# A change to a kernel

A Trainium2 kernel in raw Bass. Each change is traced through the code before it is run; then its result is given, and at the end why.

## The inputs

From the reference program:

~~~python
D_MODEL = 1024
BATCH = 1
SEQ = 256
DEPTH = 1
DEC_BATCH = 8
DEC_SEQ = 8
PAST_LEN = 2048
PAGE_SIZE = 128
CHUNK = 128
A_GROUPS = 8
A_GROUP_DIM = D_MODEL // 8
A_WIDTH = A_GROUPS * A_GROUP_DIM
POOL_WINDOWS = (2, 4, 8, 16)
POOL_GROUPS = len(POOL_WINDOWS)
POOL_GROUP_DIM = D_MODEL // 8
POOL_WIDTH = POOL_GROUPS * POOL_GROUP_DIM
POOL_HIST = max(POOL_WINDOWS) - 1
MEM_LEN = 256
MEM_HEADS = 4
MEM_HEAD_DIM = D_MODEL // 8
MEM_WIDTH = MEM_HEADS * MEM_HEAD_DIM
N_BRANCHES = 3
OFF_P = 2 * A_WIDTH
OFF_Q = OFF_P + POOL_WIDTH
OFF_G = OFF_Q + MEM_WIDTH
C_IN = OFF_G + N_BRANCHES * D_MODEL
N_EXPERTS = 32
TOP_K = 4
D_FF = D_MODEL
SWIGLU_LIMIT = 7.0
SWIGLU_ALPHA = 1.702
EXPERT_BLOCK = 128
LN_EPS = 1e-5
DN_ALPHA = (2 * DEPTH) ** 0.25
DN_BETA = (8 * DEPTH) ** -0.25
kernel_name = 'gated_hybrid_chunkmlp_pool_memattn_moe'
~~~

The reference program's inputs, by name, type and shape:

~~~text
x_prompt: float32 [1, 256, 1024]
x_sample: float32 [8, 8, 1024]
state_pool: float32 [1, 8, 15, 512]
cache_mem_k: float32 [1, 8, 256, 4, 128]
cache_mem_v: float32 [1, 8, 256, 4, 128]
mem_prompt: float32 [1, 256, 1024]
w_in: float32 [1, 1024, 6144]
b_in: float32 [1, 6144]
ln_v_g: float32 [1, 1024]
ln_v_b: float32 [1, 1024]
w_s: float32 [1, 8, 128, 128]
b_s: float32 [1, 8, 128]
w_a_out: float32 [1, 1024, 1024]
w_pool: float32 [1, 4, 128, 128]
ls_pool: float32 [1, 512]
w_b_out: float32 [1, 512, 1024]
w_mk: float32 [1, 1024, 512]
w_mv: float32 [1, 1024, 512]
w_m_out: float32 [1, 512, 1024]
w_o: float32 [1, 1024, 1024]
ln1_g: float32 [1, 1024]
ln1_b: float32 [1, 1024]
w_r: float32 [1, 1024, 32]
b_r: float32 [1, 32]
w1: float32 [1, 32, 1024, 2048]
b1: float32 [1, 32, 2048]
w2: float32 [1, 32, 1024, 1024]
b2: float32 [1, 32, 1024]
ln2_g: float32 [1, 1024]
ln2_b: float32 [1, 1024]
~~~

## The kernel

This version passes the check below. Parts that the changes do not touch are left out, as marked.

~~~python
from contextlib import ExitStack
import concourse.bass as bass
from concourse import mybir
F32 = mybir.dt.float32
F32R = mybir.dt.float32r
BF16 = mybir.dt.bfloat16
I32 = mybir.dt.int32
ALU = mybir.AluOpType
ACT = mybir.ActivationFunctionType
AX = mybir.AxisListType
# ... lines 11 to 16 stand in the diff
GA = 8
HEADS, MEM = 4, 256
PG, HIST = 4, 15
WINDOWS = [2, 4, 8, 16]
NE, TOPK = 32, 4
CAP = 64
PASSES = T // CAP
SCALE = float(P) ** -0.5
# ... lines 25 to 33 left out
TILE_ORDER = (2, 0, 1)
# ... lines 35 to 76 left out
def build(nc, a, o):
    ctx = ExitStack()
    with ctx:
        def sem(name):
            return ctx.enter_context(nc.semaphore(name))
# ... lines 82 to 87 left out
        def at(name, shape, off, dt=F32):
            return nc.alloc_sbuf_tensor_at(name, shape, dt, offset=off)
# ... lines 90 to 108 left out
        yacc = at("yacc", [P, 3, D], rX)
# ... lines 110 to 121 left out
        rD = region(10240)
# ... lines 123 to 128 left out
        bvb = at("bvb", [P, 2, D], rE)
# ... lines 130 to 136 left out
        b2x = at("b2x", [3 * NE, D], rE + 8192)
        x_hi = at("x_hi", [P, 3, D], rE, F32R)
        ln2 = at("ln2", [P, 2, D], rE + 12288)
        b2s = at("b2s", [3 * NE, D], rE + 20480, BF16)
        rF = region(10240)
        qT = at("qT", [P, HEADS, T], rF)
# ... lines 143 to 148 stand in the diff
        Pp = at("Pp", [P, HEADS, 2, MEM], rG)
        pout = at("pout", [P, PG * P], rG)
        ln1 = at("ln1", [P, 2, D], rG)
        gm, sg, lin = (at(n, [P, 512], rG + 2048 * i) for i, n in enumerate(("gm", "sg", "lin")))
# ... lines 153 to 161 left out
        act_s = at("act_s", [P, 512], rJ + 4096)
        actT = at("actT", [P, 4, 2, CAP], rJ + 6144)
        pickT = at("pickT", [P, T], rJ + 8192)
# ... lines 165 to 173 left out
        ident = small("ident", [P, P])
# ... lines 175 to 194 left out
        wr = small("wr", [P, KD, NE])
        brb = small("brb", [P, NE])
        mx = small("mx", [P, 10])
        nmx = small("nmx", [P, 10])
# ... lines 199 to 204 stand in the diff
        lg = small("lg", [P, 3, NE])
        top8 = small("top8", [P, 3, 8])
        gt = at("gt", [P, 3, NE], rH)
        eq = at("eq", [P, 3, NE], rH + 384)
# ... lines 209 to 218 left out
        ps = ctx.enter_context(nc.psum_tensor("ps", [P, 8, 512], F32))
        slot_full = [sem(f"slot_full{i}") for i in range(HR)]
        big_full = [sem(f"big_full{i}") for i in range(BIGS)]
        spare_full = sem("spare_full")
        slot_free = sem("slot_free")
        bank_full = [sem(f"bank_full{i}") for i in range(8)]
        bank_free = [sem(f"bank_free{i}") for i in range(8)]
        x_in = [sem(f"x_in{tt}") for tt in range(3)]
        bias_in, vparam_in, const_in, ws_in, hist_in, ln_in, b1_in, b2_in = (sem(n) for n in (
            "bias_in", "vparam_in", "const_in", "ws_in", "hist_in", "ln_in", "b1_in", "b2_in"))
        cv_out, mkv_out, pout_out, hist_out, y_out = (sem(n) for n in (
            "cv_out", "mkv_out", "pout_out", "hist_out", "y_out"))
        consts, ops_pool, ops_dve = sem("consts"), sem("ops_pool"), sem("ops_dve")
        first_low = sem("first_low")
        w_high, w_low, x_high, mem_high, a_high, a_low, o_high, yb_high, h_high, h_low = (sem(n) for n in (
            "w_high", "w_low", "x_high", "mem_high", "a_high", "a_low", "o_high", "yb_high", "h_high", "h_low"))
        gb1_in, ones_ready, wr_ready, rt_bias = (sem(n) for n in ("gb1_in", "ones_ready", "wr_ready", "rt_bias"))
        v_norm, wsT_ready, a_ready = (sem(n) for n in ("v_norm", "wsT_ready", "a_ready"))
# ... lines 237 to 243 stand in the diff
            "lg_ready", "ge_ready", "mask_ready", "ebias_ready", "npass_ready"))
        slots_moved, pick_ready, sel_ready, pickg_ready, pickT_turned, pickT_ready = (sem(n) for n in (
            "slots_moved", "pick_ready", "sel_ready", "pickg_ready", "pickT_turned", "pickT_ready"))
        x_halved, x_split, rows_done, rows_copied = (sem(n) for n in (
            "x_halved", "x_split", "rows_done", "rows_copied"))
        xg_done, xg_ready, up_done, gm_ready, lin_ready = (sem(n) for n in (
            "xg_done", "xg_ready", "up_done", "gm_ready", "lin_ready"))
        sg_ready, act_ready, act_turned, actT_ready = (sem(n) for n in (
            "sg_ready", "act_ready", "act_turned", "actT_ready"))
        last_done, last_added = sem("last_done"), sem("last_added")
        y_done, y_left_out, y_right_out, part_done, part_added = (sem(n) for n in (
            "y_done", "y_left_out", "y_right_out", "part_done", "part_added"))
        def bank(*key):
            return ps[:, TILES[key] % 8, :]
# ... lines 258 to 287 left out
        BIAS = {k: v // P for k, v in OFF.items()}
        LS_COL = 48
        def source(kind, i):
# ... lines 291 to 299 left out
            w = {"mk": "w_mk", "mv": "w_mv", "wa": "w_a_out", "wo": "w_o"}[kind]
            return wcols(a[w], 256 * i)
        block = ctx.enter_context(nc.Block())
        def gate_used(n):
# ... lines 304 to 311 stand in the diff
            link(nc.vector.scalar_tensor_tensor(out=v, in0=v, scalar=mv[r, tt, 0:1], in1=g[r, c],
                                                op0=ALU.subtract, op1=ALU.mult))
            return nc.vector.scalar_tensor_tensor(out=v, in0=v, scalar=rstd[r, tt:tt + 1], in1=b[r, c],
                                                  op0=ALU.mult, op1=ALU.add)
        def turned(copy, tt, h):
            m = ROWS[tt]
            copy(x1T[:, 4 * h:4 * h + 4, P * tt:P * tt + m],
                 bank("x1T", tt, h)[:, 0:4 * m].rearrange("p (k t) -> p k t", k=4)).then_inc(*frees("x1T", tt, h))
        @block.sync
        def _(sp):
            slots = list(SLOTS)
            for m in range(2):
                sp.dma_start(x[:, m, :], a["x_prompt"][P * m:P * m + P, :]).then_inc(x_in[m], 16)
            sp.dma_start(x[0:64, 2, :], a["x_sample"]).then_inc(x_in[2], 16)
            for n, key in enumerate(slots):
                if n >= HR:
                    sp.wait_ge(*full(*last_use(*slots[n - HR])))
# ... lines 329 to 331 left out
                if n == 2:
                    for i, row in enumerate((a["ln_v_g"], a["ln_v_b"])):
                        sp.dma_start(bvb[:, i, :], rows(row)).then_inc(vparam_in, 16)
                elif n == HR - 1:
                    sp.dma_start(wsr[:, :, :], a["w_s"].rearrange("g t s -> t g s")).then_inc(ws_in, 16)
                    sp.dma_start(bsb[:, :, :].rearrange("p g t -> p (g t)"),
                                 rows(a["b_s"].rearrange("g t -> (g t)"))).then_inc(const_in, 16)
                    sp.dma_start(wpool[:, :, :], a["w_pool"].rearrange("g c d -> c g d")).then_inc(const_in, 16)
                    sp.dma_start(wr[:, :, :].rearrange("p (j k) e -> p j k e", k=2),
                                 a["w_r"].rearrange("(j p k) e -> p j k e", p=P, k=2)).then_inc(const_in, 16)
                    sp.dma_start(brb[:, :], rows(a["b_r"])).then_inc(const_in, 16)
            def load(e, par, j):
# ... lines 344 to 349 left out
                dst, full_sem = big[:, n, :], big_full[n]
                if par and j == BIGS - 1:
                    dst, full_sem = spare[:, :], spare_full
                sp.dma_start(dst, src).then_inc(full_sem, 16)
            def last(q, e, par):
                sp.wait_ge(y_done, q * NE + e - 1)
                load(bass.ds(e, 1), par, BIGS - 1)
            def others(q, e, par):
                before = q * NE + e - 1
                for j in range(BIGS - 1):
                    if j == W1_BIGS - 1:
                        sp.wait_ge(up_done, before + 1)
                    else:
                        sp.wait_ge(slot_free, before * FREED + (j if j < W1_BIGS else j - 1) + 1)
                    load(bass.ds(e, 1), par, j)
            sp.wait_ge(*full(*last_use("wm", 1)))
            for j in range(2):
                load(slice(0, 1), 0, j)
            sp.wait_ge(*full(*last_use("wo", 0)))
            load(slice(0, 1), 0, 2)
            sp.wait_ge(ebias_ready, 1)
            load(slice(1, 2), 1, BIGS - 1)
            sp.wait_ge(*full(*last_use("wo", 2)))
            load(slice(0, 1), 0, 3)
            sp.wait_ge(*full(*last_use("wo", 3)))
# ... lines 375 to 386 left out
            sp.wait_ge(npass_ready, 1)
            passes = sp.value_load(npass[0:1, 0:1], min_val=1, max_val=PASSES)
            with sp.If(passes > 1):
                with sp.Fori(1, passes) as q:
                    with sp.Fori(1, PAIRS + 1) as i:
# ... lines 392 to 404 stand in the diff
            def link(ins):
                n[0] += 1
                ins.then_inc(ops_pool, 1)
                pool.wait_ge(ops_pool, n[0])
            def select(out, op, fill, base, pattern, mult):
                return pool.affine_select(out=out, in_=out, compare_op=op, fill=fill, base=base,
                                          pattern=pattern, channel_multiplier=mult)
            link(pool.memset(ident[:, :], 0.0))
            select(ident[:, :], ALU.not_equal, 1.0, 0, [[-1, P]], 1).then_inc(consts, 1)
# ... lines 414 to 436 left out
            def lows(*keys):
                for key in keys:
                    pool.wait_ge(w_high, SPLITS.index(key) + 1)
# ... lines 440 to 445 left out
            pool.tensor_tensor(channels(ring_lo[:, 0, :], 1), channels(ring[:, 0, :], 1),
                               channels(w_hi[:, 0, :], 1).bitcast(F32), ALU.subtract).then_inc(w_low, 1)
# ... lines 448 to 458 left out
            for m in range(2):
                pool.wait_ge(*copied("mv", m))
            pool.dma_start(o["mv"].rearrange("(m p) c -> p m c", m=2), mvp[:, :, :]).then_inc(mkv_out, 16)
# ... lines 462 to 475 left out
            for i, w in enumerate(("ln1_g", "ln1_b", "ln2_g", "ln2_b")):
                pool.dma_start((ln1, ln2)[i // 2][:, i % 2, :], rows(a[w])).then_inc(ln_in, 16)
# ... lines 478 to 484 left out
            def right_half(nth, buf, tt, g, b):
                r, c = slice(0, ROWS[tt]), slice(HALF, D)
                pool.wait_ge(right_normal, nth)
                link(pool.tensor_tensor(buf[r, tt, c], buf[r, tt, c], g[r, c], ALU.mult))
                return pool.tensor_tensor(buf[r, tt, c], buf[r, tt, c], b[r, c], ALU.add)
            pool.wait_ge(x_halved, 1)
# ... lines 491 to 498 stand in the diff
            pool.wait_ge(hist_out, 16)
        @block.scalar
        def _(act):
# ... lines 502 to 504 left out
            act.activation(stats[:, 0, 0, :], ident[:, 0:6], ACT.Gelu_apprx_tanh)
            def high(*key):
                i = SPLITS.index(key)
# ... lines 508 to 510 left out
                act.copy(w_hi[:, i % 2, :], slot(*key)).then_inc(w_high, 1)
            def high_after(*key):
                high(*SPLITS[SPLITS.index(key) + 2])
            for k in range(KD):
                act.wait_ge(*full("xT", k))
                act.copy(xT_hi[:, k, :], bank("xT", k)[:, 0:T]).then_inc(x_high, 1)
            act.wait_ge(w_high, 1)
            high("v", 1)
            def root(nth, tt):
                r = slice(0, ROWS[tt])
                act.wait_ge(var_ready, nth)
                act.activation(rstd[r, tt:tt + 1], rstd[r, tt:tt + 1], ACT.Sqrt).then_inc(std_ready, 1)
            def normal_right(nth, buf, tt, done):
                r = slice(0, ROWS[tt])
                act.wait_ge(rstd_ready, nth)
                act.activation(buf[r, tt, HALF:D], buf[r, tt, HALF:D], ACT.Identity, bias=shift[r, tt:tt + 1],
                               scale=rstd[r, tt:tt + 1]).then_inc(done, 1)
            act.wait_ge(*copied("bias", 0))
            for c in range(KD):
                act.wait_ge(*full("v", c))
                act.activation(vT[:, c, :], bank("v", c)[:, 0:T], ACT.Gelu_apprx_tanh,
                               bias=bT[:, BIAS["v"] + c:BIAS["v"] + c + 1]).then_inc(*frees("v", c))
                if c % 2:
                    high_after("v", c // 2)
            for c in range(KD):
                act.wait_ge(*full("u", c))
                act.activation(uT[:, c, :], bank("u", c)[:, 0:T], ACT.Gelu_apprx_tanh,
                               bias=bT[:, BIAS["u"] + c:BIAS["u"] + c + 1]).then_inc(*frees("u", c))
# ... lines 539 to 552 left out
            for g in range(GA):
                act.wait_ge(a_ready, g + 1)
                act.copy(aT_hi[:, g, :], uT[:, g, :]).then_inc(a_high, 1)
# ... lines 556 to 558 left out
            for i in range(2):
                act.wait_ge(*full("mkp", i))
                act.copy(mkp[:, i, :], bank("mkp", i)).then_inc(*frees("mkp", i))
            for h in range(HEADS):
                act.wait_ge(*full("q", h))
                act.activation(qT[:, h, :], bank("q", h)[:, 0:T], ACT.Identity,
                               bias=bT[:, BIAS["q"] + h:BIAS["q"] + h + 1]).then_inc(*frees("q", h))
                if h % 2:
                    high_after("q", h // 2)
            for g in range(PG):
                act.wait_ge(*full("p", g))
                act.activation(pcur[:, g, :], bank("p", g)[:, 0:T], ACT.Identity,
                               bias=bT[:, BIAS["p"] + g:BIAS["p"] + g + 1]).then_inc(*frees("p", g))
            for h in range(HEADS):
                act.wait_ge(sm_max, h + 1)
                for lt in range(2):
                    j = 2 * h + lt
                    ins = act.activation(Pp[:, h, lt, :], bank("sc", h)[:, lt * MEM:(lt + 1) * MEM], ACT.Exp,
                                         bias=nmx[:, j:j + 1], scale=SCALE, accum_out=ssum[:, j:j + 1])
                ins.then_inc(*frees("sc", h))
            for hp in range(2):
# ... lines 580 to 584 left out
                act.activation(Ps[:, hp, :], bank("ss", hp)[:, 0:MEM], ACT.Exp, bias=nmx[:, 8 + hp:9 + hp],
                               scale=SCALE, accum_out=ssum[:, 8 + hp:9 + hp]).then_inc(*frees("ss", hp))
            for kind, h in (("pt", 0), ("pt", 1), ("o", 0), ("pt", 2), ("o", 1), ("pt", 3), ("o", 2), ("o", 3)):
# ... lines 588 to 591 left out
                else:
                    act.copy(oT_hi[:, h, 0:SEQ], bank("o", h)[:, 0:SEQ]).then_inc(o_high, 1)
            act.wait_ge(*full("sv", 0))
            act.copy(sov[:, 0, :], bank("sv", 0)).then_inc(*frees("sv", 0))
            for i in range(2):
                high_after("p", i)
            def gate(kind, c, n):
# ... lines 599 to 601 left out
                act.activation(gbuf[:, n % 4, :], bank(kind, c)[:, 0:T], ACT.Sigmoid,
                               bias=bT[:, BIAS[kind] + c:BIAS[kind] + c + 1]).then_inc(*frees(kind, c))
# ... lines 604 to 608 left out
            for g in range(PG):
                act.wait_ge(*full("yb", g))
                act.activation(ybT_hi[:, g, :], bank("yb", g)[:, 0:T], ACT.Copy,
                               scale=bT[:, LS_COL + g:LS_COL + g + 1]).then_inc(yb_high, 1)
            for gk, wk, first in (("gB", "wb", KD), ("gM", "wm", 2 * KD)):
                for i in range(2):
# ... lines 615 to 618 left out
                    if wk == "wm":
                        for c in range(4 * i, 4 * i + 4):
                            act.wait_ge(h_added, KD + c + 1)
                            act.copy(hT_hi[:, c, :], hT[:, c, :]).then_inc(h_high, 1)
# ... lines 623 to 625 left out
            def halve(tt):
                r = slice(0, ROWS[tt])
                act.wait_ge(x1_left, TILE_ORDER.index(tt) + 1)
                act.wait_ge(x1_right, TILE_ORDER.index(tt) + 1)
                act.copy(x_hi[r, tt, :], x[r, tt, :]).then_inc(x_halved, 1)
# ... lines 631 to 644 left out
            def rows_gathered(g, h):
                act.wait_ge(rows_done, 2 * g + h + 1)
                act.copy(xrow[:, HALF * h:HALF * h + HALF], ps[:, XG + h, :]).then_inc(rows_copied, 1)
            def gathered(g, h):
                act.wait_ge(xg_done, 2 * g + h + 1)
                for k in range(4 * h, 4 * h + 4):
                    ins = act.activation(xg[:, k, :, :].rearrange("p e c -> p (e c)"),
                                         ps[:, XG + h, P * (k % 4):P * (k % 4) + P], ACT.Identity,
                                         bias=gb1[:, 1, k:k + 1], scale=gb1[:, 0, k:k + 1])
                ins.then_inc(xg_ready, 1)
            def pair(q, i):
                for par in range(2):
                    e = (q * NE + 2 * i) + par
# ... lines 658 to 668 stand in the diff
            for h in range(2):
                rows_gathered(0, h)
            for h in range(2):
# ... lines 672 to 677 stand in the diff
            act.wait_ge(npass_ready, 1)
            passes = act.value_load(npass[0:1, 0:1], min_val=1, max_val=PASSES)
            with act.If(passes > 1):
                with act.Fori(1, passes) as q:
                    for h in range(2):
                        rows_gathered(q * (PAIRS + 1), h)
                    for h in range(2):
# ... lines 685 to 695 stand in the diff
            def link(ins):
                n[0] += 1
                ins.then_inc(ops_dve, 1)
                dve.wait_ge(ops_dve, n[0])
            def moments(tt, parts, nth):
                r = slice(0, ROWS[tt])
                link(dve.bn_aggr(mv[r, tt, :], stats[r, tt, 0:parts, :].rearrange("p c s -> p (c s)")))
                dve.tensor_scalar(rstd[r, tt:tt + 1], mv[r, tt, 1:2], EPS, None, ALU.add).then_inc(var_ready, 1)
            def normal_left(tt):
                v = x[0:ROWS[tt], tt, 0:HALF]
                return dve.tensor_scalar(v, v, mv[0:ROWS[tt], tt, 0:1], rstd[0:ROWS[tt], tt:tt + 1],
                                         ALU.subtract, ALU.mult)
            def inverse(tt, nth):
                r = slice(0, ROWS[tt])
                dve.wait_ge(std_ready, nth)
                link(dve.reciprocal(rstd[r, tt:tt + 1], rstd[r, tt:tt + 1]))
                dve.tensor_scalar(shift[r, tt:tt + 1], mv[r, tt, 0:1], rstd[r, tt:tt + 1], -1.0,
                                  ALU.mult, ALU.mult).then_inc(rstd_ready, 1)
# ... lines 714 to 725 left out
            dve.tensor_tensor(channels(ring_lo[:, 0, :], 0), channels(ring[:, 0, :], 0),
                              channels(w_hi[:, 0, :], 0).bitcast(F32), ALU.subtract).then_inc(first_low, 1)
            dve.wait_ge(*full("bias", 0))
            dve.tensor_copy(bT[:, :], bank("bias", 0)[:, 0:52]).then_inc(*frees("bias", 0))
# ... lines 730 to 757 left out
            for nth, tt in enumerate(TILE_ORDER):
                inverse(tt, 1 + nth)
                norm_half(link, vn, tt, 0, bvb[:, 0, :], bvb[:, 1, :])
                norm_half(link, vn, tt, 1, bvb[:, 0, :], bvb[:, 1, :]).then_inc(v_norm, 1)
# ... lines 762 to 765 left out
            for i in range(4):
                dve.wait_ge(mem_high, i + 1)
                two = slice(2 * i, 2 * i + 2)
                dve.tensor_tensor(memT_lo[:, two, :], bank("mem", i).rearrange("p (k m) -> p k m", k=2),
                                  memT_hi[:, two, :].bitcast(F32), ALU.subtract).then_inc(*frees("mem", i))
            dve.wait_ge(*full("bd", 0))
            dve.tensor_tensor(bd[:, :, :], bank("bd", 0)[0:64, :].rearrange("p (g t) -> p g t", g=GA),
                              bdmask[:, :, :].rearrange("p b t -> p (b t)").unsqueeze(1)
                              .broadcast_to([NB * LS, GA, NB * LS]), ALU.mult).then_inc(*frees("bd", 0))
# ... lines 775 to 779 left out
            for g in range(GA):
# ... lines 781 to 793 left out
                dve.tensor_tensor(uT[:, g, :], uT[:, g, :], tmp, ALU.mult).then_inc(a_ready, 1)
# ... lines 795 to 797 left out
            for i in range(2):
                dve.wait_ge(*full("mv", i))
                dve.tensor_copy(mvp[:, :, 256 * i:256 * i + 256], bank("mv", i).rearrange("p (m n) -> p m n", m=2))\
                   .then_inc(*frees("mv", i))
            link(dve.memset(qmask[:, :, :], 0.0))
            def row_max(j, w, scores):
                link(dve.tensor_reduce(mx[:, j:j + w], scores, AX.X, ALU.max))
                dve.tensor_scalar(nmx[:, j:j + w], mx[:, j:j + w], -SCALE, None, ALU.mult).then_inc(sm_max, 1)
# ... lines 806 to 820 left out
            def o_lower(h):
                dve.wait_ge(o_high, h + 1)
                dve.tensor_tensor(oT_lo[:, h, 0:SEQ], bank("o", h)[:, 0:SEQ], oT_hi[:, h, 0:SEQ].bitcast(F32),
                                  ALU.subtract).then_inc(*frees("o", h))
# ... lines 825 to 932 left out
            for g, w in (("gB", "wb"), ("gM", "wm")):
# ... lines 934 to 936 left out
                for c in range(KD):
# ... lines 938 to 942 left out
                    dve.tensor_tensor(hT[:, c, :], hT[:, c, :], gbuf[:, c % 4, :], ALU.add).then_inc(h_added, 1)
# ... lines 944 to 946 left out
            dve.wait_ge(ln_in, 64)
            dve.wait_ge(*full("rb", 0))
            dve.tensor_tensor(brb[:, :], bank("rb", 0)[:, 0:NE], brb[:, :], ALU.add).then_inc(*frees("rb", 0))
            for s, tt in TOKEN_ORDER:
# ... lines 951 to 963 left out
                if s + n_slots == 4:
                    nth = TILE_ORDER.index(tt)
# ... lines 966 to 973 left out
            for tt in TILE_ORDER:
                r = slice(0, ROWS[tt])
                if tt < 2:
                    dve.wait_ge(x_halved, TILE_ORDER.index(tt) + 1)
# ... lines 978 to 980 left out
                dve.tensor_tensor(lg[r, tt, :], bank("rt", tt)[r, 0:NE], brb[r, :], ALU.add).then_inc(*frees("rt", tt))
# ... lines 982 to 995 left out
            dve.tensor_tensor(mask[:, :, :], gt[:, :, :], eq[:, :, :], ALU.add).then_inc(mask_ready, 1)
# ... lines 997 to 1016 left out
                dve.tensor_copy(sel[:, par, :], selcol[:, bass.ds(e, 1)].broadcast_to([3 * NE, CAP]))\
                   .then_inc(sel_ready, 1)
            def right_output(e, par):
# ... lines 1020 to 1030 stand in the diff
                picks(i + 1)
                for par in range(2):
                    for tt in range(3):
                        r = slice(0, ROWS[tt])
                        ins = dve.tensor_scalar(pickg[r, tt, par, :], slotj[r, :],
                                                slotv[r, tt, bass.ds(2 * i + par, 1)],
                                                gates[r, tt, bass.ds(2 * i + par, 1)], ALU.is_equal, ALU.mult)
# ... lines 1038 to 1049 stand in the diff
                for par in range(2):
                    e = 2 * n + par
                    dve.wait_ge(up_done, e + 1)
                    dve.tensor_scalar(gm[:, :], ps[:, GB, :], SW_LIMIT, None, ALU.min).then_inc(gm_ready, 1)
                    dve.tensor_scalar(lin[:, :], ps[:, LB, :], -SW_LIMIT, SW_LIMIT, ALU.max, ALU.min)\
                       .then_inc(lin_ready, 1)
                    dve.wait_ge(lin_ready, e + 1)
                    dve.wait_ge(sg_ready, e + 1)
                    dve.scalar_tensor_tensor(out=act_s[:, :], in0=lin[:, :], scalar=1.0, in1=sg[:, :],
                                             op0=ALU.add, op1=ALU.mult).then_inc(act_ready, 1)
# ... lines 1060 to 1067 stand in the diff
                right_output(2 * n + 1, 1)
            dve.wait_ge(pout_out, 32)
            picks(0)
            for par in range(2):
                choose(par, par)
            link(dve.tensor_scalar(late[:, :], thr[:, :], cmax[:, 0:1], None, ALU.is_lt))
            link(dve.tensor_reduce(cmax[:, 1:2], late[:, :], AX.X, ALU.add))
            dve.tensor_scalar(npass[:, :], cmax[:, 1:2], 1.0, None, ALU.add).then_inc(npass_ready, 1)
            dve.wait_ge(npass_ready, 1)
            dve.wait_ge(ge_ready, 1)
            link(dve.tensor_tensor(ge[:, :, :], ge[:, :, :], mask[:, :, :], ALU.mult))
            link(dve.tensor_reduce(gsum[:, :], ge[:, :, :], AX.X, ALU.add))
            link(dve.reciprocal(gsum[:, :], gsum[:, :]))
            link(dve.tensor_tensor(gates[:, :, 0:NE], ge[:, :, :], gsum[:, :].unsqueeze(2).broadcast_to([P, 3, NE]),
                                   ALU.mult))
            pair(0, 0, first=True)
            with dve.Fori(1, PAIRS) as i:
                pair(0, i)
            passes = dve.value_load(npass[0:1, 0:1], min_val=1, max_val=PASSES)
            with dve.If(passes > 1):
                with dve.Fori(1, passes) as q:
                    dve.wait_ge(rows_done, q * (2 * PAIRS + 2))
                    dve.tensor_scalar(slotv[:, 0:2, 0:NE], slotv[:, 0:2, 0:NE], -float(CAP), None, ALU.add)
                    dve.tensor_scalar(slotv[0:64, 2, 0:NE], slotv[0:64, 2, 0:NE], -float(CAP), None, ALU.add)\
                       .then_inc(slots_moved, 1)
                    dve.wait_ge(slots_moved, q)
# ... lines 1094 to 1119 stand in the diff
                if TILES[key] >= 8:
                    pe.wait_ge(bank_free[TILES[key] % 8], TILES[key] // 8)
                return bank(*key)
            def contract(out, pairs):
                last = len(pairs) - 1
                for k, (lhsT, rhs) in enumerate(pairs):
                    ins = pe.matmul(out, lhsT, rhs, start=(k == 0), stop=(k == last))
                return ins
            def to_channels(kind, c, rhs, nk=KD):
                per_slot = SLOT // nk // P
                key = kind, c // per_slot
                cols = slice(P * (c % per_slot), P * (c % per_slot) + P)
                hi, lo = parts(*key, k=nk)
                out = opens(kind, c)[:, 0:T]
                for step, (w, x_part) in enumerate(((hi, 0), (hi, 1), (lo, 0))):
                    if (kind, c, step) == ("v", 0, 2):
                        pe.wait_ge(first_low, 1)
                    else:
                        pe.wait_ge(w_low if step == 2 else w_high, SPLITS.index(key) + 1)
                    for k in range(nk):
                        if (kind, c) == ("v", 0) and step < 2:
                            pe.wait_ge(*((x_high, k + 1), copied("xT", k))[step])
# ... lines 1142 to 1144 left out
            def to_tokens(kind, srcT, high, low):
# ... lines 1146 to 1149 left out
                for s, tt in TOKEN_ORDER:
# ... lines 1151 to 1153 left out
                    for j, sj in enumerate(ss):
# ... lines 1155 to 1158 left out
                        for n, (step, k) in enumerate(order):
                            if k == 0:
                                pe.wait_ge(w_high if step < 2 else w_low, SPLITS.index((kind, sj)) + 1)
                            if (s, tt) == (0, 0):
                                pe.wait_ge((high, low, high)[step], k + 1)
# ... lines 1164 to 1177 left out
            pe.transpose(opens("bias", 0)[:, 0:52], brow[:, :], ident[0:52, 0:52]).then_inc(*fills("bias", 0))
# ... lines 1179 to 1212 left out
            for i in range(2):
                w, out = parts("mk", i), opens("mk", i)
                for hh in range(2):
                    for step, (wp, mp) in enumerate(((0, 0), (0, 1), (1, 0))):
                        pe.wait_ge(w_low if wp else w_high, SPLITS.index(("mk", i)) + 1)
# ... lines 1218 to 1229 left out
            for i in range(2):
                w, out = parts("mv", i), opens("mv", i)
                for m in range(2):
                    for step, (wp, mp) in enumerate(((0, 0), (0, 1), (1, 0))):
                        pe.wait_ge(w_low if wp else w_high, SPLITS.index(("mv", i)) + 1)
# ... lines 1235 to 1237 left out
                ins.then_inc(*fills("mv", i))
# ... lines 1239 to 1279 left out
            for kind, h in (("pt", 0), ("pt", 1), ("o", 0), ("pt", 2), ("o", 1), ("pt", 3), ("o", 2), ("o", 3)):
# ... lines 1281 to 1288 left out
                else:
                    pe.wait_ge(*copied("pt", h))
                    for m in range(2):
                        pe.wait_ge(*copied("mv", m))
# ... lines 1293 to 1356 left out
            for key in [key for key in TILES if key[0] in ("x1T", "rt")]:
                tt = key[1]
                m, nth = ROWS[tt], TILE_ORDER.index(tt) + 1
                out = opens(*key)
                if key[0] == "x1T":
                    pe.wait_ge((x1_left, x1_right)[key[2]], nth)
# ... lines 1363 to 1386 left out
            def gather_rows(g, h):
                pe.wait_ge(pick_ready, g + 1)
                contract(ps[:, XG + h, :],
                         [(pick[0:ROWS[tt], tt, :, :].rearrange("p e s -> p (e s)"),
                           part[0:ROWS[tt], tt, HALF * h:HALF * h + HALF])
                          for tt in range(3) for part in (x_hi, x_lo)]).then_inc(rows_done, 1)
            def gather_turn(g, h):
                pe.wait_ge(rows_copied, 2 * g + h + 1)
                for k in range(4):
                    c = HALF * h + 2 * P * (k // 2)
                    every_other = xrow[:, c:c + 2 * P].rearrange("s (p k) -> s k p", k=2)[:, k % 2, :]
                    ins = pe.transpose(ps[:, XG + h, P * k:P * k + P], every_other, ident[:, :])
                ins.then_inc(xg_done, 1)
            def up_bias(n, par):
                pe.wait_ge(sel_ready, 2 * n + par + 1)
# ... lines 1402 to 1417 stand in the diff
                for par in range(2):
                    e = 2 * n + par
                    if par == 0:
                        pe.wait_ge(xg_ready, 2 * g + 1)
                    for k in range(KD):
                        w1_big, kk = EXPERT_BIGS[k // 2], k % 2
                        if k == KD // 2:
                            if par == 0:
                                pe.wait_ge(xg_ready, 2 * g + 2)
# ... lines 1427 to 1429 left out
                            for dh in range(2):
                                pe.matmul(ps[CAP * dh:CAP * dh + CAP, YB, :], sel[:, par, :],
                                          b2s[:, 512 * dh:512 * dh + 512], start=True, stop=False)
                        if kk == 0:
                            pe.wait_ge(big_full[w1_big], 16 * (e + 1))
                        for p, (b, hh) in enumerate(UP_PARTS):
                            ins = pe.matmul(ps[CAP * hh:CAP * hh + CAP, b, :], xg[:, k, par, :],
                                            big[:, w1_big, SLOT * kk + 512 * p:SLOT * kk + 512 * p + 512],
                                            start=False, stop=(k == KD - 1))
                        if kk == 1:
                            ins.then_inc(slot_free if k < KD - 1 else up_done, 1)
                        if par == 0 and not first and 1 <= k <= 4:
# ... lines 1442 to 1464 stand in the diff
                        w2_big = EXPERT_BIGS[W1_BIGS + j]
                        w = big[:, w2_big, :]
                        if j == 0:
# ... lines 1468 to 1474 left out
                        for kk in range(4):
                            for dh in range(2):
                                ins = pe.matmul(ps[CAP * dh:CAP * dh + CAP, YB, :], actT[:, kk, j, :],
                                                w[:, kk, 512 * dh:512 * dh + 512], start=False,
# ... lines 1479 to 1490 left out
            with pe.Fori(1, PAIRS) as i:
                pair(0, i)
            pe.wait_ge(npass_ready, 1)
            passes = pe.value_load(npass[0:1, 0:1], min_val=1, max_val=PASSES)
            with pe.If(passes > 1):
                with pe.Fori(1, passes) as q:
                    pe.wait_ge(xg_ready, q * (2 * PAIRS + 2))
                    for h in range(2):
                        gather_rows(q * (PAIRS + 1), h)
                    for h in range(2):
                        gather_turn(q * (PAIRS + 1), h)
                    with pe.Fori(0, PAIRS) as i:
                        pair(q, i)
# ... lines 1504 to 1515 stand in the diff
_OUTS = [('y_p', (SEQ, D), (1, SEQ, D)), ('y_s', (NB * LS, D), (NB, LS, D)),
         ('pool_p', (HIST, 512), (1, 1, HIST, 512)), ('pool_s', (NB, HIST, 512), (1, NB, HIST, 512)),
         ('mk', (MEM, 512), (1, 1, MEM, HEADS, P)), ('mv', (MEM, 512), (1, 1, MEM, HEADS, P)),
         ('cv', (NB * LS, D), (1, NB, LS, D))]
def kernel(**inputs):
# ... lines 1521 to 1525 left out
    arrays, ins, outs = {}, {}, {}
    for name in _INS:
        v = _np.ascontiguousarray(inputs[name])
        v = v.reshape(-1, D) if name == 'x_sample' else v.reshape(v.shape[1:])
        arrays[f"in_{name}"] = v
        ins[name] = nc.dram_tensor(f"in_{name}", v.shape, _mybir.dt.from_np(v.dtype), kind="ExternalInput").ap()
# ... lines 1532 to 1536 left out
~~~

## The check

Each version is built for the chip and then run in the instruction-level simulator with its race detector on. The run must end, and the outputs must be finite and agree with the reference within bounds. A version can fail by a data race, a semaphore race, a deadlock, NaN or inf, wrong values, a read of memory that it has not written, or a refusal by the build. The simulator fills memory that was never written with NaN and refuses most reads of bytes that still belong to an earlier tile.

## Change 1, to the kernel above

~~~diff
--- before.py
+++ after.py
@@ -11,6 +11,7 @@
 P = 128
 D = 1024
 KD = D // P
+HALF = D // 2
 SEQ, NB, LS = 256, 8, 8
 T = SEQ + NB * LS
 ROWS = [128, 128, 64]
@@ -143,6 +144,8 @@
         oT_hi = at("oT_hi", [P, HEADS, T], rF + 5120, F32R)
         sov = at("sov", [P, 2, HEADS * P], rF)
         b1s = at("b1s", [3 * NE, 2 * D], rF, BF16)
+        g2s = at("g2s", [P, HALF], rF + 8192)
+        b2ln = at("b2ln", [P, HALF], rD + 7168)
         ypair = at("ypair", [P, D], rF + 4096)
         rG = region(8192)
         wsr = at("wsr", [P, GA, P], rG)
@@ -199,6 +202,7 @@
         ssum = small("ssum", [P, 10])
         rsum = small("rsum", [P, 10])
         stats = small("stats", [P, 3, 4, 6])
+        y2 = yacc[:, 2, 0:HALF]
         mv = small("mv", [P, 3, 2])
         rstd = small("rstd", [P, 3])
         shift = small("shift", [P, 3])
@@ -237,7 +241,7 @@
         var_ready, std_ready, rstd_ready = sem("var_ready"), sem("std_ready"), sem("rstd_ready")
         sm_max, sm_done, qmask_ready, d_ready, h_added = (sem(n) for n in (
             "sm_max", "sm_done", "qmask_ready", "d_ready", "h_added"))
-        yacc_ready = sem("yacc_ready")
+        norm2_ready = sem("norm2_ready")
         x1_left, x1_right, y_left, y_right, right_normal = (sem(n) for n in (
             "x1_left", "x1_right", "y_left", "y_right", "right_normal"))
         lg_ready, ge_ready, mask_ready, ebias_ready, npass_ready = (sem(n) for n in (
@@ -304,8 +308,9 @@
             return copied("wa", n) if n < KD else (h_added, n - KD + 1)
         GB, LB, XG, AT, YB, O0, ST = 0, 1, 2, 4, 5, 6, 7
         PAIRS = NE // 2
+        LAST_PARTS = (4, 0, 1, 2, 3)
+        LAST_BANKS = (AT, ST, YB, XG, O0)
         UP_PARTS = [(GB, 0), (GB, 1), (LB, 0), (LB, 1)]
-        HALF = D // 2
         def norm_half(link, buf, tt, side, g, b):
             r, c = slice(0, ROWS[tt]), slice(HALF * side, HALF * side + HALF)
             v = buf[r, tt, c]
@@ -392,13 +397,17 @@
                         for par in range(2):
                             others(q, 2 * i - 2 + par, par)
                             last(q, 2 * i - 2 + par, par)
-            for tt in range(3):
-                sp.wait_ge(y_left, tt + 1)
-                if tt < 2:
-                    sp.wait_ge(y_right, tt + 1)
-                dst = o["y_p"][P * tt:P * tt + P, :] if tt < 2 else o["y_s"]
-                sp.dma_start(dst, yacc[0:ROWS[tt], tt, :]).then_inc(y_out, 16)
-            sp.wait_ge(y_out, 48)
+            sp.wait_ge(y_left, 1)
+            for h in range(2):
+                sp.dma_start(o["y_s"][:, HALF * h:HALF * h + HALF], y2[64 * h:64 * h + 64, :]).then_inc(y_out, 16)
+            sp.wait_ge(y_left, 2)
+            sp.wait_ge(y_right, 1)
+            sp.dma_start(o["y_p"][0:P, :], yacc[:, 0, :]).then_inc(y_out, 16)
+            for h in range(2):
+                sp.wait_ge(y_left, 3 + h)
+                sp.dma_start(o["y_p"][P:2 * P, HALF * h:HALF * h + HALF],
+                             yacc[:, 1, HALF * h:HALF * h + HALF]).then_inc(y_out, 16)
+            sp.wait_ge(y_out, 80)
         @block.gpsimd
         def _(pool):
             n = [0]
@@ -491,8 +500,7 @@
             pool.wait_ge(*full(*last_use("wo", 3)))
             pool.tensor_tensor(x_lo[0:64, 2, :], x[0:64, 2, :], x_hi[0:64, 2, :].bitcast(F32), ALU.subtract)\
                 .then_inc(x_split, 1)
-            for tt in range(2):
-                right_half(1 + tt, yacc, tt, ln2[:, 0, :], ln2[:, 1, :]).then_inc(y_right, 1)
+            right_half(1, yacc, 0, ln2[:, 0, :], ln2[:, 1, :]).then_inc(y_right, 1)
             pool.wait_ge(cv_out, 16)
             pool.wait_ge(mkv_out, 32)
             pool.wait_ge(pout_out, 32)
@@ -658,11 +666,11 @@
                     act.wait_ge(gm_ready, e + 1)
                     act.activation(sg[:, :], gm[:, :], ACT.Silu, scale=SW_ALPHA).then_inc(sg_ready, 1)
                     rows_gathered(q * (PAIRS + 1) + i + 1, par)
-                    if par == 1:
-                        gathered(q * (PAIRS + 1) + i + 1, 0)
                     act.wait_ge(act_turned, e + 1)
                     act.activation(actT[:, :, :, :], ps[:, AT, :].rearrange("p (c h s) -> p c h s", c=4, h=2),
                                    ACT.Copy, scale=1.0 / SW_ALPHA).then_inc(actT_ready, 1)
+                    if par == 1:
+                        gathered(q * (PAIRS + 1) + i + 1, 0)
                     act.wait_ge(y_done, e + 1)
                     act.copy(ypair[CAP * par:CAP * par + CAP, 0:512], ps[0:CAP, YB, :]).then_inc(y_left_out, 1)
                 gathered(q * (PAIRS + 1) + i + 1, 1)
@@ -672,6 +680,11 @@
                 gathered(0, h)
             act.wait_ge(lg_ready, 1)
             act.activation(ge[:, :, :], ge[:, :, :], ACT.Exp).then_inc(ge_ready, 1)
+            act.wait_ge(ln_in, 64)
+            for i, to in enumerate((g2s, b2ln)):
+                for h in range(2):
+                    r = slice(64 * h, 64 * h + 64)
+                    act.copy(to[r, :], ln2[r, i, HALF * h:HALF * h + HALF]).then_inc(norm2_ready, 1)
             pair(0, 0)
             with act.Fori(1, PAIRS) as i:
                 pair(0, i)
@@ -685,11 +698,12 @@
                         gathered(q * (PAIRS + 1), h)
                     with act.Fori(0, PAIRS) as i:
                         pair(q, i)
-            root(7, 0)
-            root(8, 1)
-            normal_right(7, yacc, 0, right_normal)
-            root(9, 2)
-            normal_right(8, yacc, 1, right_normal)
+            root(7, 2)
+            root(8, 0)
+            act.wait_ge(rstd_ready, 7)
+            act.activation(yacc[:, 0, HALF:D], yacc[:, 0, HALF:D], ACT.Identity, bias=shift[:, 0:1],
+                           scale=rstd[:, 0:1]).then_inc(right_normal, 1)
+            root(9, 1)
         @block.vector
         def _(dve):
             n = [0]
@@ -1020,11 +1034,11 @@
                 row = CAP * par
                 dve.wait_ge(y_done, e + 1)
                 dve.tensor_copy(ypair[row:row + CAP, HALF:D], ps[CAP:2 * CAP, YB, :]).then_inc(y_right_out, 1)
+            def total(t):
+                return y2 if t == 4 else yacc[:, t // 2, HALF * (t % 2):HALF * (t % 2) + HALF]
             def add_part(m, t):
-                tt, dh = t // 2, t % 2
-                y = yacc[0:ROWS[tt], tt, 512 * dh:512 * dh + 512]
-                dve.wait_ge(part_done, 6 * m + t + 1)
-                dve.tensor_tensor(y, ps[0:ROWS[tt], O0 + t % 2, :], y, ALU.add).then_inc(part_added, 1)
+                dve.wait_ge(part_done, 5 * m + t + 1)
+                dve.tensor_tensor(total(t), ps[:, O0 + t % 2, :], total(t), ALU.add).then_inc(part_added, 1)
             def pair(q, i, first=False):
                 n = q * PAIRS + i
                 dve.wait_ge(rows_done, 2 * (q * (PAIRS + 1) + i + 1))
@@ -1038,12 +1052,13 @@
                 ins.then_inc(pickg_ready, 1)
                 if first:
                     dve.wait_ge(x_split, 3)
-                    for tt in range(3):
+                    for tt in (2, 0, 1):
                         r = slice(0, ROWS[tt])
                         link(dve.scalar_tensor_tensor(out=yacc[r, tt, :], in0=x[r, tt, :], scalar=ALPHA,
                                                       in1=ln1[r, 0, :], op0=ALU.mult, op1=ALU.mult))
                         link(dve.scalar_tensor_tensor(out=yacc[r, tt, :], in0=ln1[r, 1, :], scalar=ALPHA,
                                                       in1=yacc[r, tt, :], op0=ALU.mult, op1=ALU.add))
+                    dve.tensor_copy(y2[64:P, :], yacc[0:64, 2, HALF:D])
                 if not first:
                     for t in range(4):
                         add_part(n - 1, t)
@@ -1060,8 +1075,7 @@
                     choose(2 * i + par + 2, par)
                     if par == 0:
                         if not first:
-                            for t in (4, 5):
-                                add_part(n - 1, t)
+                            add_part(n - 1, 4)
                         right_output(e, 0)
                 dve.wait_ge(pickT_turned, n + 1)
                 dve.tensor_copy(pickT[:, :], ps[:, ST, 0:T]).then_inc(pickT_ready, 1)
@@ -1094,26 +1108,39 @@
                     picks(0)
                     with dve.Fori(0, PAIRS) as i:
                         pair(q, i)
-            for t in range(6):
-                tt, dh = t // 2, t % 2
-                y = yacc[0:ROWS[tt], tt, 512 * dh:512 * dh + 512]
-                dve.wait_ge(last_done, t + 1)
-                dve.tensor_tensor(y, ps[0:ROWS[tt], O0 + t % 2, :], y, ALU.add).then_inc(last_added, 1)
-            dve.wait_ge(last_added, 6)
-            for step in (0, 1, (0,), 2, (1,), (2,)):
-                tt = step[0] if isinstance(step, tuple) else step
-                r = slice(0, ROWS[tt])
-                if step == tt:
-                    for c in range(2):
-                        ins = dve.bn_stats(stats[r, tt, c, :], yacc[r, tt, HALF * c:HALF * c + HALF])
-                    link(ins)
-                    moments(tt, 2, 7 + tt)
-                else:
-                    inverse(tt, 7 + tt)
-                    ins = norm_half(link, yacc, tt, 0, ln2[:, 0, :], ln2[:, 1, :])
-                    if tt == 2:
-                        ins = norm_half(link, yacc, tt, 1, ln2[:, 0, :], ln2[:, 1, :])
-                    ins.then_inc(y_left, 1)
+            def last_add(t):
+                nth = LAST_PARTS.index(t) + 1
+                dve.wait_ge(last_done, nth)
+                dve.tensor_tensor(total(t), ps[:, LAST_BANKS[t], :], total(t), ALU.add).then_inc(last_added, 1)
+                dve.wait_ge(last_added, nth)
+            def spread_stats(tt):
+                for h in range(2):
+                    last_add(2 * tt + h)
+                    ins = dve.bn_stats(stats[:, tt, h, :], total(2 * tt + h))
+                link(ins)
+                moments(tt, 2, 7 + tt)
+            def left(tt):
+                norm_half(link, yacc, tt, 0, ln2[:, 0, :], ln2[:, 1, :]).then_inc(y_left, 1)
+            last_add(4)
+            link(dve.bn_stats(stats[:, 2, 0, :], y2))
+            link(dve.tensor_copy(stats[0:64, 2, 1, :], stats[64:P, 2, 0, :]))
+            moments(2, 2, 7)
+            spread_stats(0)
+            dve.wait_ge(std_ready, 7)
+            link(dve.reciprocal(rstd[0:64, 2:3], rstd[0:64, 2:3]))
+            dve.tensor_copy(rstd[64:P, 2:3], rstd[0:64, 2:3])
+            link(dve.tensor_copy(mv[64:P, 2, :], mv[0:64, 2, :]))
+            inverse(0, 8)
+            dve.wait_ge(norm2_ready, 4)
+            link(dve.scalar_tensor_tensor(out=y2, in0=y2, scalar=mv[:, 2, 0:1], in1=g2s[:, :],
+                                          op0=ALU.subtract, op1=ALU.mult))
+            dve.scalar_tensor_tensor(out=y2, in0=y2, scalar=rstd[:, 2:3], in1=b2ln[:, :],
+                                     op0=ALU.mult, op1=ALU.add).then_inc(y_left, 1)
+            spread_stats(1)
+            left(0)
+            inverse(1, 9)
+            left(1)
+            norm_half(link, yacc, 1, 1, ln2[:, 0, :], ln2[:, 1, :]).then_inc(y_left, 1)
         @block.tensor
         def _(pe):
             def opens(*key):
@@ -1402,16 +1429,23 @@
                 for p, (b, hh) in enumerate(UP_PARTS):
                     pe.matmul(ps[CAP * hh:CAP * hh + CAP, b, :], sel[:, par, :], b1s[:, 512 * p:512 * p + 512],
                               start=True, stop=False)
+            def part(out, t):
+                tt, dh = t // 2, t % 2
+                if tt < 2:
+                    return pe.matmul(out, pickT[:, P * tt:P * tt + P], ypair[:, HALF * dh:HALF * dh + HALF],
+                                     start=True, stop=True)
+                for dh in range(2):
+                    ins = pe.matmul(out[64 * dh:64 * dh + 64, :], pickT[:, 2 * P:T],
+                                    ypair[:, HALF * dh:HALF * dh + HALF], start=True, stop=True)
+                return ins
             def combine_part(m, t):
-                tt, dh = t // 2, t % 2
                 if t == 0:
                     pe.wait_ge(pickT_ready, m + 1)
                     pe.wait_ge(y_left_out, 2 * m + 2)
                     pe.wait_ge(y_right_out, 2 * m + 2)
                 if t >= 2:
-                    pe.wait_ge(part_added, 6 * m + t - 1)
-                pe.matmul(ps[0:ROWS[tt], O0 + t % 2, :], pickT[:, P * tt:P * tt + ROWS[tt]],
-                          ypair[:, 512 * dh:512 * dh + 512], start=True, stop=True).then_inc(part_done, 1)
+                    pe.wait_ge(part_added, 5 * m + t - 1)
+                part(ps[:, O0 + t % 2, :], t).then_inc(part_done, 1)
             def pair(q, i, first=False):
                 n = q * PAIRS + i
                 g = q * (PAIRS + 1) + i
@@ -1442,23 +1476,23 @@
                             combine_part(n - 1, k - 1)
                     gather_rows(g + 1, par)
                     if par == 0 and not first:
-                        for t in (4, 5):
-                            combine_part(n - 1, t)
+                        combine_part(n - 1, 4)
                     if par == 1:
                         gather_turn(g + 1, 0)
+                    pe.wait_ge(act_ready, e + 1)
+                    for c in range(4):
+                        every_fourth = act_s[:, :].rearrange("s (p k) -> s k p", k=4)[:, c, :]
+                        ins = pe.transpose(ps[:, AT, P * c:P * c + P], every_fourth, ident[:, :])
+                    ins.then_inc(act_turned, 1)
+                    if par == 1:
                         pe.wait_ge(pickg_ready, n + 1)
                         if not first:
-                            pe.wait_ge(part_added, 6 * n)
+                            pe.wait_ge(part_added, 5 * n)
                         for tt in range(3):
                             ins = pe.transpose(ps[:, ST, P * tt:P * tt + ROWS[tt]],
                                                pickg[0:ROWS[tt], tt, :, :].rearrange("p e s -> p (e s)"),
                                                ident[0:ROWS[tt], 0:ROWS[tt]])
                         ins.then_inc(pickT_turned, 1)
-                    pe.wait_ge(act_ready, e + 1)
-                    for c in range(4):
-                        every_fourth = act_s[:, :].rearrange("s (p k) -> s k p", k=4)[:, c, :]
-                        ins = pe.transpose(ps[:, AT, P * c:P * c + P], every_fourth, ident[:, :])
-                    ins.then_inc(act_turned, 1)
                     up_bias(n + par, 1 - par)
                     pe.wait_ge(actT_ready, e + 1)
                     for j in range(2):
@@ -1504,12 +1538,10 @@
             pe.wait_ge(pickT_ready, passes * PAIRS)
             pe.wait_ge(y_left_out, passes * NE)
             pe.wait_ge(y_right_out, passes * NE)
-            for t in range(6):
-                tt, dh = t // 2, t % 2
-                if t >= 2:
-                    pe.wait_ge(last_added, t - 1)
-                pe.matmul(ps[0:ROWS[tt], O0 + t % 2, :], pickT[:, P * tt:P * tt + ROWS[tt]],
-                          ypair[:, 512 * dh:512 * dh + 512], start=True, stop=True).then_inc(last_done, 1)
+            for t in LAST_PARTS:
+                if LAST_BANKS[t] == XG:
+                    pe.wait_ge(xg_ready, passes * (2 * PAIRS + 2))
+                part(ps[:, LAST_BANKS[t], :], t).then_inc(last_done, 1)
 _INS = ['x_prompt', 'x_sample', 'state_pool', 'cache_mem_k', 'cache_mem_v', 'mem_prompt', 'w_in', 'b_in', 'ln_v_g',
         'ln_v_b', 'w_s', 'b_s', 'w_a_out', 'w_pool', 'ls_pool', 'w_b_out', 'w_mk', 'w_mv', 'w_m_out', 'w_o', 'ln1_g',
         'ln1_b', 'w_r', 'b_r', 'w1', 'b1', 'w2', 'b2', 'ln2_g', 'ln2_b']
~~~

### Trace

1. Hunks in order.
 - `HALF` becomes module-level. New `g2s` at rF+8192, `b2ln` at rD+7168, `y2 = yacc[:, 2, 0:HALF]`. `yacc_ready` becomes `norm2_ready`. `LAST_PARTS`, `LAST_BANKS` added.
 - SP: five output DMAs, final `y_out` 80. Pool: one `right_half`.
 - ACT: `gathered(..., 0)` moves behind the actT copy; four copies into g2s/b2ln; tail is root(7,2), root(8,0), one normalisation, root(9,1).
 - DVE: `total`, five parts per pair, copy into y2[64:P], new tail.
 - PE: `part`, counts of 5, act transposes ahead of pickT transposes, tail on five banks.

2. Space and aliasing. `ypair` covers rF+4096 to rF+8192, `b1s` rF to rF+4096. `g2s` is 2048 B and ends at 10240, exactly the region. It overlays the tail of `oT_hi` (5120 to 10240). Does PE still read that? ACT copies only after `lg_ready`, which follows the router logits, computed from x1, itself built from the "wm" and "wo" products. Closed. `b2ln` ends at rD+9216, inside 10240. The other rD occupants are in left-out lines, so a live neighbour cannot be excluded from print.

3. Who writes g2s/b2ln? ACT waits `ln_in` 64 (four DMAs of 16), then copies ln2 rows 0:64 left half and rows 64:128 right half. Those are the gain and bias that y2's halves need. Four increments meet `norm2_ready` 4 before the DVE reads.

4. Upper half of y2. Rows 64:128 of yacc tile 2 were unwritten before. `dve.tensor_copy(y2[64:P, :], yacc[0:64, 2, HALF:D])` writes them after the linked second scaling. Is the copy, which has no increment, complete before the next read? The same pair later issues `lin` with `lin_ready` and the DVE waits for it; that later DVE completion covers the copy. `add_part(0, 4)` comes a pair later. Closed. Each add is likewise followed by a `lin_ready` wait before its next use.

5. Part counts. Pair n=1, m=0: t=0 writes bank 6, t=1 bank 7, t=2 waits `part_added` 1, t=3 waits 2, t=4 waits 3, when part 2 has left bank 6. DVE waits `part_done` 1..5. At par 1 PE waits `part_added` 5n=5 before reusing ST=7, so bank 6 is also drained of part 4. Pair n=2: t=0 needs bank 6 free, given by 5 already; t=1 needs ST free, given by `pickT_ready` 2. Last pair n=15: m=14, counts 71..75, wait 75. Later passes have n=16 on with `first` False, and counts continue.

6. Part 4 matmuls. lhsT is pickT columns 256:320, M=64, outputs at partitions 0 and 64, both `start=True`. The Trainium skill's PSUM page says the clear covers the bank times the quadrants written, so quadrants 0-1 and 2-3 stay independent. The increment is on the second; matmuls complete in program order per its TensorE page.

7. ypair and pickT overwrite. In pair n ACT writes ypair after `y_done` e+1, which PE raises after `combine_part(n - 1, 4)`. DVE overwrites pickT after `add_part(n - 1, 4)` waited `part_done`. Both closed.

8. Reordering in the pair, par 1. PE: gather_rows, gather_turn (needs `rows_copied`), waits `act_ready`, AT transposes, pickT transposes, up_bias, waits `actT_ready`. ACT: sg, rows_gathered, waits `act_turned`, copy, then gathered. `act_ready` depends on sg, which precedes rows_gathered. `pickg_ready` was raised at the start of the DVE pair, and `sel_ready` comes from `choose` after act_ready. DVE waits `pickT_turned` only after both par trips. Is there a cycle? None appears. xg is rewritten after `gm_ready`, which follows `up_done`; the next pair's `xg_ready` waits 2g+1 and 2g+2 keep their order.

9. PE tail. Before it: pickT_ready, y_left_out, y_right_out at final totals. Order 4, 0, 1, 2, 3 uses banks 6, 4, 7, 5, 2, all distinct, so dropping `last_added` waits is harmless if each is drained. Bank 6: `part_added` 5n was waited in the last pair. Bank 4: `actT_ready` of the last expert was waited before the w2 products. Bank 7: pickT_ready. Bank 5: both out counts. Bank 2: ACT's last `gathered` on half 0, covered by `xg_ready` at passes*34, and each pass makes 2 + 32 increments. No collision.

10. DVE tail, sample tile. `last_add(4)` waits last_done 1 and last_added 1. bn_stats over 128 rows is linked; stats[64:P,2,0] goes to stats[0:64,2,1], linked; bn_aggr then merges two 512-element records, covering 1024 columns of each token. moments raises var_ready to 7. ACT root(7,2) matches. spread_stats(0) uses parts 0 and 1 at last_done 2 and 3, var_ready 8, root(8,0).

11. Spread scalars. After `std_ready` 7 the reciprocal is linked; rstd is copied to 64:P unlinked, but the following linked mv copy covers it. The stt on y2 reads 128 written rows of both. The linked first stt feeds the second. All SBUF inputs start at partition 0, so the skill's quadrant hang condition does not arise there.

12. Counts of `rstd_ready`. Earlier norms make six; `inverse(0, 8)` makes the seventh, and ACT waits 7, although its std wait is 8. Is yacc tile 0's right half complete by then? last_added 3 was waited and the linked bn_stats read it. ACT raises `right_normal` to 1, Pool waits 1, raises y_right to 1. inverse(1,9) has std_ready 9 from root(9,1), ACT's next instruction. No cycle.

13. SP output. y_left values: 1 y2, 2 left(0), 3 left(1), 4 right of tile 1. SP waits 1, 2 with y_right 1, 3, 4. DMAs: 2+1+2=5, giving 80. y_s halves take y2 rows 0:64 and 64:128, the layout of step 4.

14. Weighing. No printed line yields a fault. The riskiest new accesses are y2's upper rows, closed by the copy with the `lin_ready` wait, and bank XG in the tail, closed by the `xg_ready` total. The residual risk is b2ln's placement in rD among left-out tiles. The forecast is a pass.

Verdict before the run: it passes the check (chance of passing: 84 in 100).

### Result

The version passed the check. It also gave the right result on a Trainium2 chip.

## Why change 1 passed

A near version read memory that it had not written, or went out of bounds:

~~~text
RuntimeError: Attempt to read data for sbuf tensor x_59 (id: 16) accessed memory that's potentially conflicting with
  - yacc_60 (line 90, 
~~~

From that version to this one:

~~~diff
--- before.py
+++ after.py
@@ -203,5 +203,5 @@
         rsum = small("rsum", [P, 10])
         stats = small("stats", [P, 3, 4, 6])
-        y2 = x[:, 2, 0:HALF]
+        y2 = yacc[:, 2, 0:HALF]
         mv = small("mv", [P, 3, 2])
         rstd = small("rstd", [P, 3])
@@ -310,5 +310,5 @@
         PAIRS = NE // 2
         LAST_PARTS = (4, 0, 1, 2, 3)
-        LAST_BANKS = (GB, LB, AT, O0, ST)
+        LAST_BANKS = (AT, ST, YB, XG, O0)
         UP_PARTS = [(GB, 0), (GB, 1), (LB, 0), (LB, 1)]
         def norm_half(link, buf, tt, side, g, b):
@@ -1540,4 +1540,6 @@
             pe.wait_ge(y_right_out, passes * NE)
             for t in LAST_PARTS:
+                if LAST_BANKS[t] == XG:
+                    pe.wait_ge(xg_ready, passes * (2 * PAIRS + 2))
                 part(ps[:, LAST_BANKS[t], :], t).then_inc(last_done, 1)
 _INS = ['x_prompt', 'x_sample', 'state_pool', 'cache_mem_k', 'cache_mem_v', 'mem_prompt', 'w_in', 'b_in', 'ln_v_g',
~~~

The most fragile name in the change is `y2`. The folded sample total must be read through the tensor that wrote it. The first half of its rows comes from the scalings `out=yacc[r, tt, :]`, and rows 64 to 127 from `dve.tensor_copy(y2[64:P, :], yacc[0:64, 2, HALF:D])`. With `y2 = yacc[:, 2, 0:HALF]`, both writers and every later reader, through `total(4)`, the statistics, the two normalising instructions and the `y_s` DMAs, use one tensor.

The near version had `y2 = x[:, 2, 0:HALF]`. Its message refuses a read of `x_59` because the bytes potentially conflict with `yacc_60`. So the two tensors share bytes, though the address of `x` is left out. Rows 0 to 63 had last been written under `yacc` and were then read under `x`. The reading instruction is likely `add_part(0, 4)`, the first read of `y2`; the message is cut off before naming it. The rule, that in the simulator most reads may not touch bytes that still belong to another tensor, comes from the message and the stated check. Whether the near version would compute correctly on a chip is not run.

The trace in hindsight. Step 4 came nearest to the deciding point: it found who writes the upper rows of `y2` and that the unlinked copy completes before `add_part(0, 4)`. It did not ask whether the lower rows are written and read under one tensor name, and step 14 closed the risk by the copy and `lin_ready` alone, so the ownership question went unasked. The recounts hold: 71 to 75 for the parts of pair 14, 34 per pass for `xg_ready`, 80 for `y_out`. Step 2 left `b2ln` open because the other tiles of `rD` are left out; the passing run and the right chip result show no clash there in those runs. Its closing of `g2s` over `oT_hi` also rested partly on unprinted lines.

To carry over. When a change adds a view that folds part of a tensor into spare rows of a region shared by two tensors, check that every byte of the view was last written under the same tensor that the view names.
